# A change to a kernel

A Trainium2 kernel in raw Bass. Each change is traced through the code before it is run; then its result is given, and at the end why.

## The inputs

From the reference program:

~~~python
D_MODEL = 1024
BATCH = 1
SEQ = 1024
DEPTH = 1
HEAD_DIM = 64
SB_HEADS = 8
SWA_HEADS = 8
SWA_KV_HEADS = 2
SWA_GROUP = SWA_HEADS // SWA_KV_HEADS
D_SB = SB_HEADS * HEAD_DIM
D_SWA = SWA_HEADS * HEAD_DIM
D_SWA_KV = SWA_KV_HEADS * HEAD_DIM
D_MIX = D_SB + D_SWA
D_IN = 3 * D_SB + D_SWA + 2 * D_SWA_KV
Q_BLOCK = 128
WINDOW = 128
PEER_HEADS = 8
N_KEYS = 128
N_EXPERTS = N_KEYS * N_KEYS
PEER_TOPK = 16
D_KEY = 256
D_HALF = D_KEY // 2
TOKEN_CHUNK = 128
EPS = 1e-6
kernel_name = "hybrid_stickbreak_swa_peer_block"
_drawn_inputs = setup_inputs
def setup_inputs(seed: int = 0) -> dict:
    key = jax.random.key(seed)
    ks = jax.random.split(key, 14)
    f32 = jnp.float32
    L = DEPTH
    return {
        "x": jax.random.normal(ks[0], (BATCH, SEQ, D_MODEL), f32),
        "norm1_g": 1.0 + 0.02 * jax.random.normal(ks[1], (L, D_MODEL), f32),
        "w_in": jax.random.normal(ks[2], (L, D_MODEL, D_IN), f32) * D_MODEL ** -0.5,
        "sb_out_g": 1.0 + 0.02 * jax.random.normal(ks[3], (L, D_SB), f32),
        "swa_out_g": 1.0 + 0.02 * jax.random.normal(ks[4], (L, D_SWA), f32),
        "swa_sinks": 0.5 * jax.random.normal(ks[5], (L, SWA_HEADS), f32),
        "w_out": jax.random.normal(ks[6], (L, D_MIX, D_MODEL), f32) * D_MIX ** -0.5,
        "norm2_g": 1.0 + 0.02 * jax.random.normal(ks[7], (L, D_MODEL), f32),
        "peer_w_q": jax.random.normal(ks[8], (L, D_MODEL, PEER_HEADS * D_KEY), f32) * D_MODEL ** -0.5,
        "peer_keys1": jax.random.normal(ks[9], (L, PEER_HEADS, N_KEYS, D_HALF), f32) * D_HALF ** -0.5,
        "peer_keys2": jax.random.normal(ks[10], (L, PEER_HEADS, N_KEYS, D_HALF), f32) * D_HALF ** -0.5,
        "peer_u": jax.random.normal(ks[11], (L, N_EXPERTS, D_MODEL), f32) * D_MODEL ** -0.5,
        "peer_v": jax.random.normal(ks[12], (L, N_EXPERTS, D_MODEL), f32) * PEER_HEADS ** -0.5,
        "final_g": 1.0 + 0.02 * jax.random.normal(ks[13], (D_MODEL,), f32),
    }
def setup_inputs(seed=0):
    import zlib
    import numpy as np
    out = dict(_drawn_inputs(seed))
    spreads = {}
    factors = {'sb_out_g': 11.541,
     'swa_out_g': 37.359,
     'swa_sinks': 64.0,
     'norm2_g': 10.44,
     'final_g': 20.702}
    for name, (base, spread) in spreads.items():
        noise = np.random.default_rng([zlib.crc32(name.encode()), seed]).standard_normal(out[name].shape)
        drawn = base * np.exp(spread * noise) if base else spread * noise
        out[name] = __import__('jax').numpy.asarray(drawn.astype(out[name].dtype))
    for name, factor in factors.items():
        out[name] = (out[name] * factor).astype(out[name].dtype)
    return out
~~~

## The kernel

This version passes the check below. Parts that the changes do not touch are left out, as marked.

~~~python
from contextlib import ExitStack
import concourse.bass as bass
from concourse import mybir
F32 = mybir.dt.float32
I32 = mybir.dt.int32
U32 = mybir.dt.uint32
ALU = mybir.AluOpType
ACT = mybir.ActivationFunctionType
AX = mybir.AxisListType.X
P = 128
SEQ = 1024
D = 1024
TILES = SEQ // P
CH = D // P
HALF = 512
DH = 64
HEADS = 8
D_SB = HEADS * DH
KV = 2
GRP = HEADS // KV
D_IN = 3 * D_SB + HEADS * DH + 2 * KV * DH
COLS = 256
PH = 8
NK = 128
TOPK = 16
PICKS = PH * TOPK
SIDES = 2 * PH
# ... lines 28 to 36 left out
def bcast(ap, shape):
    return ap.to_broadcast(shape)
def constants(nc, ctx, sem):
    def sb(name, shape, dt=F32):
        return ctx.enter_context(nc.sbuf_tensor(name, shape, dt))
# ... lines 42 to 46 left out
    dist_i = sb("dist_i", [P, 2 * P], I32)
# ... lines 48 to 53 left out
    with nc.Block() as block:
# ... lines 55 to 73 left out
        def _(dve):
# ... lines 75 to 77 left out
            for h in range(HEADS):
                at = h // GRP * GRP + place4(h % GRP)
                nc.vector.tensor_scalar(bias[:, at, :], dist[:], -(2.0 ** -(8.0 * (h + 1) / HEADS)), None,
                                        ALU.mult).then_inc(slope_done, 1)
    return ident, tri, ones, bias, minus_half
def project(nc, sem, x, norm1_g, w_in, ident, minus_half, qk_t, sb_v, wq_t, wk_t, sw_v):
    groups = D_IN // COLS
    ring = 4
    XR = 4
    w_view = w_in.rearrange("(c p) n -> p c n", p=P)
    with ExitStack() as ctx:
# ... lines 89 to 91 left out
        w = ctx.enter_context(nc.sbuf_tensor("pj_w", [P, ring, CH, COLS], F32))
# ... lines 93 to 99 left out
        w_loaded = [sem(f"pj_w_in{s}") for s in range(ring)]
# ... lines 101 to 110 left out
        for g in range(groups):
            for j in range(2):
# ... lines 113 to 116 left out
                elif 3 * D_SB <= col < 3 * D_SB + HEADS * DH:
# ... lines 118 to 128 left out
        with nc.Block() as block:
            @block.sync
            def _(sp):
                with nc.allow_non_contiguous_dma(reason="one gain per feature, 4 KB in all"):
# ... lines 133 to 137 left out
                for g in range(groups):
                    if g >= ring:
                        sp.wait_ge(acc_full, ends[g - ring])
                    sp.dma_start(w[:, g % ring, :, :], w_view[:, :, g * COLS:(g + 1) * COLS]).then_inc(
                        w_loaded[g % ring], 16)
            @block.scalar
            def _(act):
# ... lines 145 to 150 left out
                for n, (_, _, _, _, dest, scale) in enumerate(units):
                    act.wait_ge(acc_full, n + 1)
                    width = dest.shape[-1]
                    nc.scalar.activation(dest, acc[:, n % 4, 0:width], ACT.Copy, scale=scale).then_inc(acc_read, 1)
# ... lines 155 to 160 left out
            def _(dve):
                def evacuate(t):
                    dve.wait_ge(turned, t + 1)
                    nc.vector.tensor_tensor(h_t[:, :, t * P:(t + 1) * P], tp[:, t % 2, :, :],
                                            bcast(g_t[:, :].unsqueeze(2), [P, CH, P]), ALU.mult).then_inc(ht_ready, 1)
                dve.wait_ge(g_in, 16)
                for t in range(TILES):
                    dve.wait_ge(squared, t + 1)
                    nc.vector.tensor_scalar(ms[:, t:t + 1], ss[:, t:t + 1], 1.0 / D, EPS, ALU.mult,
                                            ALU.add).then_inc(mean_done, 1)
                    dve.wait_ge(rstd_done, t + 1)
                    nc.vector.tensor_scalar(xn[:, t % 2, :], xs[:, t % XR, :], rstd[:, t:t + 1], None,
                                            ALU.mult).then_inc(normed, 1)
# ... lines 174 to 177 left out
            def _(pe):
# ... lines 179 to 186 left out
                for n, (g, kind, at, part, dest, _) in enumerate(units):
                    slot = w[:, g % ring, :, :]
                    if n == 0 or units[n - 1][0] != g:
                        pe.wait_ge(w_loaded[g % ring], 16 * (g // ring + 1))
                    if n >= 4:
                        pe.wait_ge(acc_read, n - 3)
                    for c in range(CH):
# ... lines 194 to 197 left out
                        elif kind == "t":
# ... lines 199 to 205 left out
def stick(nc, sem, tri, ones, qk_t, sb_v, mixed):
    steps = [(i, kb) for i in range(TILES) for kb in range(i, -1, -1)]
    W = HEADS * P
    with ExitStack() as ctx:
# ... lines 210 to 236 left out
        with nc.Block() as block:
# ... lines 238 to 270 left out
                    for h in range(HEADS):
                        last = nc.tensor.matmul(o[:, i % 2, h * DH:(h + 1) * DH],
                                                a[:, n % 2, place(h) * P:(place(h) + 1) * P],
                                                sb_v[:, kb, h * DH:(h + 1) * DH],
                                                start=kb == i and h == 0, stop=kb == 0,
                                                skip_group_check=True)
                    last.then_inc(pv_done, 1)
                scores(0)
                scores(1)
                for n in range(len(steps)):
                    if n + 2 < len(steps):
                        scores(n + 2)
                    suffix(n)
                    if n >= 1:
                        values(n - 1)
                values(len(steps) - 1)
            @block.scalar
            def _(act):
                def copy(n):
                    act.wait_ge(z_ready, n + 1)
                    if n >= 3:
                        act.wait_ge(diff_done, n - 2)
                    nc.scalar.activation(zs[:, n % 3, :], z[:, n % 2, :], ACT.Copy).then_inc(z_copied, 1)
                def log_terms(n):
                    act.wait_ge(abs_done, n + 1)
                    nc.scalar.activation(lsp[:, n % 2, :], lsp[:, n % 2, :], ACT.Exp, scale=-1.0).then_inc(exp_done, 1)
                    act.wait_ge(exp_done, n + 1)
                    nc.scalar.activation(lsp[:, n % 2, :], lsp[:, n % 2, :], ACT.Ln, bias=1.0).then_inc(log_done, 1)
                def weights(n):
                    i, kb = steps[n]
                    act.wait_ge(diff_done, n + 1)
# ... lines 302 to 307 stand in the diff
                for n in range(len(steps)):
                    if n + 2 < len(steps):
                        copy(n + 2)
                    if n + 1 < len(steps):
                        log_terms(n + 1)
                    weights(n)
            @block.vector
            def _(dve):
                def read_out(i):
                    dve.wait_ge(pv_done, (i + 1) * (i + 2) // 2)
                    nc.vector.tensor_copy(mixed[:, i, 0:D_SB], o[:, i % 2, :]).then_inc(o_read, 1)
                def magnitude(n):
                    dve.wait_ge(z_copied, n + 1)
                    if n >= 2:
                        dve.wait_ge(soft_done, n - 1)
                    nc.vector.scalar_tensor_tensor(out=lsp[:, n % 2, :], in0=zs[:, n % 3, :], scalar=-1.0,
                                                   in1=zs[:, n % 3, :], op0=ALU.mult, op1=ALU.max).then_inc(abs_done, 1)
                magnitude(0)
                magnitude(1)
                for n, (i, kb) in enumerate(steps):
                    dve.wait_ge(log_done, n + 1)
                    if n >= 2:
                        dve.wait_ge(sum_done, n - 1)
                    nc.vector.scalar_tensor_tensor(out=soft[:, n % 3, :], in0=zs[:, n % 3, :], scalar=0.0,
                                                   in1=lsp[:, n % 2, :], op0=ALU.max, op1=ALU.add).then_inc(soft_done, 1)
                    if n + 1 < len(steps) and is_sum(n + 1):
                        dve.wait_ge(soft_done, n + 1)
                        if is_sum(n):
                            dve.wait_ge(later_done, sums[n])
                        else:
                            dve.wait_ge(soft_cut, i + 1)
                        if n >= 1:
                            dve.wait_ge(sum_done, n)
                        nc.vector.tensor_tensor(later[:, (n + 1) % 2, :], carry_of(n), soft[:, n % 3, :],
                                                ALU.add).then_inc(later_done, 1)
# ... lines 343 to 347 left out
                    nc.vector.tensor_tensor(a[:, n % 2, :], zs[:, n % 3, :], csum[:, :], ALU.subtract).then_inc(diff_done, 1)
# ... lines 349 to 363 left out
def window(nc, sem, sinks, ident, bias, wq_t, wk_t, sw_v, mixed):
    steps = [(i, kv) for i in range(TILES) for kv in range(KV)]
    with ExitStack() as ctx:
# ... lines 367 to 396 left out
        with nc.Block() as block:
# ... lines 398 to 443 left out
            def _(dve):
                def soften(n):
# ... lines 446 to 453 left out
                    nc.vector.tensor_tensor(p[:, b, :, k0:], s[:, b, :, k0:], bias[:, kv * GRP:(kv + 1) * GRP, k0:],
                                            ALU.add).then_inc(biased, 1)
                    dve.wait_ge(biased, n + 1)
                    nc.vector.tensor_reduce(top[:, b, :], p[:, b, :, k0:], AX, ALU.max).then_inc(top_done, 1)
# ... lines 458 to 460 left out
                    nc.vector.tensor_scalar(neg[:, b, :], peak[:, b, :], -1.0, None, ALU.mult).then_inc(neg_done, 1)
                    nc.vector.tensor_tensor(sd[:, b, :], sk, peak[:, b, :], ALU.subtract).then_inc(neg_done, 1)
# ... lines 463 to 468 left out
                def finish(n):
# ... lines 470 to 472 left out
                    nc.vector.tensor_tensor(den[:, b, :], rs[:, b, :], es[:, b, :], ALU.add).then_inc(den_done, 1)
# ... lines 474 to 477 left out
                    dest = mixed[:, i, D_SB + kv * GRP * DH:D_SB + (kv + 1) * GRP * DH]
                    nc.vector.tensor_tensor(dest.rearrange("p (b a d) -> p a b d", a=2, d=DH),
                                            o[:, b, 0:GRP * DH].rearrange("p (a b d) -> p a b d", a=2, d=DH),
                                            bcast(rden[:, b, :].rearrange("p (a b) -> p a b", a=2).unsqueeze(3),
                                                  [P, 2, GRP // 2, DH]), ALU.mult).then_inc(o_read, 1)
# ... lines 483 to 496 left out
            def _(act):
                for n, (i, kv) in enumerate(steps):
# ... lines 499 to 502 left out
                    for g in range(GRP):
                        nc.scalar.activation(p[:, b, g, k0:], p[:, b, g, k0:], ACT.Exp, bias=neg[:, b, g:g + 1],
                                             accum_out=rs[:, b, g:g + 1])
                    nc.scalar.activation(es[:, b, :], sd[:, b, :], ACT.Exp).then_inc(p_ready, 1)
def mix(nc, sem, x, sb_g, sw_g, w_out, norm2_g, ident, minus_half, mixed, x1_dram, x2_dram, x2_t):
    with ExitStack() as ctx:
# ... lines 509 to 514 left out
        x1 = ctx.enter_context(nc.sbuf_tensor("mx_x1", [P, 2, D], F32))
        x2 = ctx.enter_context(nc.sbuf_tensor("mx_x2", [P, 2, D], F32))
# ... lines 517 to 543 left out
        with nc.Block() as block:
            def store(sp, t):
                sp.wait_ge(x1_ready, t + 1)
                sp.dma_start(x1_dram[t * P:(t + 1) * P, :], x1[:, t % 2, :]).then_inc(x1_out[t % 2], 16)
                sp.wait_ge(gained2, t + 1)
                sp.dma_start(x2_dram[t * P:(t + 1) * P, :], x2[:, t % 2, :]).then_inc(x2_out[t % 2], 16)
# ... lines 550 to 566 left out
            def _(act):
                for t in range(-1, TILES + 1):
# ... lines 569 to 577 left out
                    if 0 <= t < TILES:
# ... lines 579 to 582 left out
                        nc.scalar.activation(x2[:, t % 2, :], x1[:, t % 2, :], ACT.Square,
# ... lines 584 to 588 left out
            def _(dve):
                for t in range(-1, TILES):
                    if t + 1 < TILES:
# ... lines 592 to 596 left out
                        nc.vector.tensor_reduce(hs[:, 0, :], o3, AX, ALU.add).then_inc(sums, 1)
                        dve.wait_ge(sums, 2 * n + 1)
                        nc.vector.tensor_scalar(hs[:, 1, :], hs[:, 0, :], 1.0 / DH, EPS, ALU.mult, ALU.add).then_inc(sums, 1)
                        dve.wait_ge(head_rstd, n + 1)
                        nc.vector.tensor_tensor(o3, mixed[:, n, :].rearrange("p (h d) -> p h d", d=DH),
                                                bcast(hs[:, 2, :].unsqueeze(2), [P, NH, DH]), ALU.mult).then_inc(scaled, 1)
                    if t >= 0:
# ... lines 604 to 608 left out
                        nc.vector.tensor_tensor(x1[:, t % 2, :], y[:, t % 2, :], xr[:, t % 2, :], ALU.add).then_inc(x1_ready, 1)
                        dve.wait_ge(squared2, t + 1)
                        nc.vector.tensor_scalar(rs[:, 1, t:t + 1], rs[:, 0, t:t + 1], 1.0 / D, EPS, ALU.mult,
                                                ALU.add).then_inc(mean2, 1)
                        dve.wait_ge(rstd2, t + 1)
                        nc.vector.tensor_scalar(x2[:, t % 2, :], x1[:, t % 2, :], rs[:, 2, t:t + 1], None,
                                                ALU.mult).then_inc(scaled2, 1)
            @block.gpsimd
            def _(pool):
                pool.wait_ge(g_in, 48)
                for t in range(-1, TILES):
                    if t + 1 < TILES:
# ... lines 621 to 624 left out
                        nc.gpsimd.tensor_tensor(on[:, n % 2, :], on[:, n % 2, :], g1[:], ALU.mult).then_inc(gained, 1)
                    if t >= 0:
# ... lines 627 to 630 left out
                        nc.gpsimd.tensor_tensor(x2[:, t % 2, :], x2[:, t % 2, :], g2[:], ALU.mult).then_inc(gained2, 1)
            @block.tensor
            def _(pe):
                for t in range(-1, TILES + 1):
# ... lines 635 to 654 left out
                    if t - 1 >= 0:
# ... lines 656 to 658 left out
                        for c in range(CH):
                            last = nc.tensor.transpose(tp2[:, c, :], x2[:, (t - 1) % 2, c * P:(c + 1) * P], ident[:])
                        last.then_inc(turned2, 1)
def key_scores(nc, sem, w_q, keys1, keys2, ident, x2_t, score_dram):
    ring = 3
    w_view = w_q.rearrange("(c p) n -> p c n", p=P)
    with ExitStack() as ctx:
        keys = ctx.enter_context(nc.sbuf_tensor("ks_keys", [P, SIDES, P], F32))
        keys_t = ctx.enter_context(nc.sbuf_tensor("ks_keys_t", [P, SIDES, NK], F32))
        w = ctx.enter_context(nc.sbuf_tensor("ks_w", [P, ring, CH, COLS], F32))
# ... lines 669 to 674 left out
        w_loaded = [sem(f"ks_w_in{k}") for k in range(ring)]
# ... lines 676 to 681 left out
        stored = [sem(f"ks_stored{k}") for k in range(4)]
# ... lines 683 to 686 left out
        with nc.Block() as block:
            @block.sync
            def _(sp):
                sp.dma_start(side_view[:, :, 0, :], keys1.rearrange("h n d -> n h d")).then_inc(keys_in, 16)
                sp.dma_start(side_view[:, :, 1, :], keys2.rearrange("h n d -> n h d")).then_inc(keys_in, 16)
                for g in range(groups):
                    if g >= ring:
                        sp.wait_ge(s_ready, 4 * (g - ring + 1))
                    sp.dma_start(w[:, g % ring, :, :], w_view[:, :, g * COLS:(g + 1) * COLS]).then_inc(
                        w_loaded[g % ring], 16)
            @block.gpsimd
            def _(pool):
                for n, (b, hf) in enumerate(units):
                    pool.wait_ge(s_read, n + 1)
                    pool.dma_start(score_view[:, 4 * hf:4 * hf + 4, b, :], out[:, n % 4, :, :]).then_inc(stored[n % 4], 16)
                for k in range(4):
                    pool.wait_ge(stored[k], 16 * (len(units) // 4))
# ... lines 704 to 711 left out
            def _(dve):
# ... lines 713 to 715 left out
                for n in range(len(units)):
                    dve.wait_ge(s_ready, n + 1)
                    if n >= 4:
                        dve.wait_ge(stored[n % 4], 16 * (n // 4))
                    nc.vector.tensor_copy(out[:, n % 4, :, :], s[:, n % 2, :, :]).then_inc(s_read, 1)
            @block.tensor
            def _(pe):
# ... lines 723 to 730 left out
                def query(n):
                    b, hf = units[n]
                    g = b * P // COLS
                    if n % 4 == 0:
                        pe.wait_ge(w_loaded[g % ring], 16 * (g // ring + 1))
                    if n >= 2:
                        pe.wait_ge(qt_ready, n - 1)
                    for c in range(CH):
                        last = nc.tensor.matmul(q[:, n % 2, :], w[:, g % ring, c, (b % 2) * P:(b % 2 + 1) * P],
# ... lines 740 to 748 left out
                                                start=True, stop=True)
                    last.then_inc(s_ready, 1)
                query(0)
                for n in range(len(units)):
                    if n + 1 < len(units):
                        query(n + 1)
                    score(n)
def experts(nc, sem, ident, score_dram, x1_dram, x2_dram, peer_u, peer_v, final_g, out):
    RG = 8
    GROUPS = PICKS // RG
    score_t = score_dram.rearrange("(t p) n -> t p n", p=P)
    x1_v = x1_dram.rearrange("(t p) n -> t p n", p=P)
    x2_v = x2_dram.rearrange("(t p) n -> t p n", p=P)
    out_v = out.rearrange("(t p) n -> t p n", p=P)
    with ExitStack() as ctx:
        def sb(name, shape, dt=F32):
            return ctx.enter_context(nc.sbuf_tensor(name, shape, dt))
        u = sb("ex_u", [P, RG, D])
        v = sb("ex_v", [P, RG, D])
        diag = sb("ex_diag", [P, RG, P])
        sc = sb("ex_sc", [P, SIDES, NK])
        left = sb("ex_left", [P, SIDES, NK])
        cand = sb("ex_cand", [P, PH, TOPK, TOPK])
        cleft = sb("ex_cleft", [P, PH, TOPK, TOPK])
        half_v = sb("ex_half_v", [P, SIDES, TOPK])
        half_i = sb("ex_half_i", [P, SIDES, TOPK], U32)
        half_f = sb("ex_half_f", [P, SIDES, TOPK])
        best = sb("ex_best", [P, PH, TOPK])
        pos = sb("ex_pos", [P, PH, TOPK], U32)
        part_i = sb("ex_part_i", [P, 2, PICKS], U32)
        part_f = sb("ex_part_f", [P, 2, PICKS])
# ... lines 780 to 793 stand in the diff
        hid = sb("ex_hid", [P, PICKS])
        ga = sb("ex_ga", [P, 4, PICKS])
        wt = sb("ex_wt", [P, PICKS])
        x1 = sb("ex_x1", [P, D])
        y = sb("ex_y", [P, D])
        ysq = sb("ex_ysq", [P, D])
        gf = sb("ex_gf", [P, D])
        fs = sb("ex_fs", [P, 8])
        acc = ctx.enter_context(nc.psum_tensor("ex_acc", [P, D], F32))
        setup = sem("ex_setup")
        gf_in = sem("ex_gf_in")
        sc_in = sem("ex_sc_in")
        x1_in = sem("ex_x1_in")
        x2_in = sem("ex_x2_in")
        stored = sem("ex_stored")
        u_full = [sem(f"ex_u_full{k}") for k in range(RG)]
        v_full = [sem(f"ex_v_full{k}") for k in range(RG)]
        u_free = sem("ex_u_free")
        v_free = sem("ex_v_free")
# ... lines 813 to 819 stand in the diff
        act_done = sem("ex_act")
        exp_asked = sem("ex_exp_asked")
        gelu_asked = sem("ex_gelu_asked")
        gelu_done = sem("ex_gelu_done")
        wt_ready = sem("ex_wt_ready")
        diag_ready = sem("ex_diag_ready")
        y_ready = sem("ex_y_ready")
        y_squared = sem("ex_y_squared")
        root_asked = sem("ex_root_asked")
        root_done = sem("ex_root_done")
        y_free = sem("ex_y_free")
        y_done = sem("ex_y_done")
        tick = sem("ex_tick")
        def hold(engine, signal, value):
            engine.wait_ge(signal, value)
            engine.sem_inc(tick, 1)
        with nc.Block() as block:
            @block.sync
            def _(sp):
                sp.sem_inc(y_free, 1)
                sp.dma_start(gf[:], final_g.partition_broadcast(P)).then_inc(gf_in, 16)
# ... lines 841 to 856 stand in the diff
            @block.gpsimd
            def _(pool):
                nc.gpsimd.iota(ramp_i[:], pattern=[[1, TOPK]], base=0, channel_multiplier=0).then_inc(setup, 1)
                nc.gpsimd.memset(zero_i[:], 0).then_inc(setup, 1)
# ... lines 861 to 871 stand in the diff
                            hold(pool, free, at + k + 1)
# ... lines 873 to 887 stand in the diff
                def link(ins, base):
# ... lines 889 to 895 stand in the diff
                    link(nc.vector.drain(), base)
                    for b in range(SIDES):
# ... lines 898 to 903 stand in the diff
                    for b in range(SIDES):
                        last = nc.vector.max_index(half_i[:, b, 8:16], half_v[:, b, 8:16], left[:, b, :])
                    link(last, base)
                    link(nc.vector.tensor_copy(half_f[:], half_i[:]), base)
                    for h in range(PH):
                        last = nc.vector.tensor_tensor(
# ... lines 910 to 917 stand in the diff
                    for h in range(PH):
# ... lines 919 to 924 stand in the diff
                    for h in range(PH):
                        last = nc.vector.max_index(pos[:, h, 8:16], best[:, h, 8:16], flat2[h])
                    link(last, base)
                    pos_flat = pos[:].rearrange("p h k -> p (h k)")
# ... lines 929 to 955 stand in the diff
                    for k in range(RG):
                        dve.wait_ge(u_full[k], 16 * (t * GROUPS + j + 1))
                        nc.vector.tensor_tensor_reduce(out=prod[:], in0=u[:, k, :], in1=x2[:], scale=1.0, scalar=0.0,
                                                       op0=ALU.mult, op1=ALU.add,
                                                       accum_out=dots[:, k:k + 1]).then_inc(u_free, 1)
                        dve.wait_ge(u_free, at + RG + k + 1)
                    nc.vector.tensor_copy(hid[:, bass.ds(j * RG, RG)], dots[:]).then_inc(dot_done, 1)
                    hold(dve, dot_done, t * GROUPS + j + 1)
                def weigh(t, base, has_prev):
                    nc.vector.tensor_tensor(ga[:, 0, :], hid[:], hid[:], ALU.mult).then_inc(hid_ready, 1)
                    dve.wait_ge(hid_ready, t + 1)
                    link(nc.vector.tensor_scalar(ga[:, 1, :], ga[:, 0, :], GELU_A, 1.0, ALU.mult, ALU.add), base)
                    link(nc.vector.tensor_tensor(ga[:, 0, :], ga[:, 1, :], hid[:], ALU.mult), base)
                    nc.vector.tensor_scalar(ga[:, 2, :], ga[:, 0, :], -50.0, None, ALU.max).then_inc(gelu_asked, 1)
                    dve.wait_ge(gelu_done, t + 1)
                    link(nc.vector.tensor_scalar(ga[:, 1, :], ga[:, 3, :], 1.0, None, ALU.add), base)
                    link(nc.vector.reciprocal(ga[:, 0, :], ga[:, 1, :]), base)
# ... lines 973 to 979 stand in the diff
                    dve.wait_ge(x1_in, 16 * (t + 1))
                    dve.wait_ge(y_free, t + 1)
                    nc.vector.tensor_tensor(y[:], acc[:], x1[:], ALU.add).then_inc(y_ready, 1)
                    dve.wait_ge(y_squared, t + 1)
                    nc.vector.tensor_scalar(fs[:, 1:2], fs[:, 0:1], 1.0 / D, EPS, ALU.mult, ALU.add).then_inc(root_asked, 1)
                    dve.wait_ge(root_done, 2 * (t + 1))
                    link(nc.vector.tensor_tensor(fs[:, 4:5], fs[:, 3:4], fs[:, 1:2], ALU.mult), base)
                    link(nc.vector.tensor_tensor(fs[:, 5:6], fs[:, 4:5], fs[:, 3:4], ALU.mult), base)
                    link(nc.vector.tensor_scalar(fs[:, 6:7], fs[:, 5:6], -0.5, 1.5, ALU.mult, ALU.add), base)
                    link(nc.vector.tensor_tensor(fs[:, 7:8], fs[:, 6:7], fs[:, 3:4], ALU.mult), base)
                    link(nc.vector.tensor_scalar(y[:], y[:], fs[:, 7:8], None, ALU.mult), base)
                    nc.vector.tensor_tensor(y[:], y[:], gf[:], ALU.mult).then_inc(y_done, 1)
                dve.wait_ge(setup, 2)
# ... lines 993 to 1009 stand in the diff
                probe = len_of_tile()
                with dve.Fori(1, TILES - 1) as t:
                    tile(t, (t - 1) * probe + after_first, False, True)
                assert steps[0] == probe
                steps[0] = 0
                base = after_first + (TILES - 2) * probe
                tile(TILES - 1, base, True, True)
                finish(TILES - 1, base)
            @block.scalar
# ... lines 1019 to 1025 stand in the diff
                def square(t):
                    act.wait_ge(y_ready, t + 1)
                    nc.scalar.activation(ysq[:], y[:], ACT.Square, accum_out=fs[:, 0:1]).then_inc(y_squared, 1)
                    act.wait_ge(root_asked, t + 1)
# ... lines 1030 to 1055 stand in the diff
                def group(t, j, first, last):
                    at = t * PICKS + j * RG
                    for k in range(RG):
                        pe.wait_ge(v_full[k], 16 * (t * GROUPS + j + 1))
                        pe.wait_ge(diag_ready, at + k + 1)
                        for hf in range(2):
                            ins = nc.tensor.matmul(acc[:, hf * HALF:(hf + 1) * HALF], diag[:, k, :],
                                                   v[:, k, hf * HALF:(hf + 1) * HALF],
                                                   start=first and k == 0, stop=last and k == RG - 1)
                        ins.then_inc(v_free, 1)
                def tile(t):
                    group(t, 0, True, False)
                    with pe.Fori(1, GROUPS - 1) as j:
                        group(t, j, False, False)
                    group(t, GROUPS - 1, False, True)
                tile(0)
                with pe.Fori(1, TILES) as t:
                    pe.wait_ge(y_ready, t)
                    tile(t)
def len_of_tile():
    return 6 + 5 + (10 + 2 + 2 * 3 + 2 + 3)
def build(nc, x, norm1_g, w_in, sb_out_g, swa_out_g, swa_sinks, w_out, norm2_g, peer_w_q, peer_keys1, peer_keys2,
          peer_u, peer_v, final_g, out):
    x1_dram = nc.dram_tensor("x1_scratch", (SEQ, D), F32, kind="Internal").ap()
    x2_dram = nc.dram_tensor("x2_scratch", (SEQ, D), F32, kind="Internal").ap()
    score_dram = nc.dram_tensor("score_scratch", (SEQ, SIDES * NK), F32, kind="Internal").ap()
    with ExitStack() as ctx:
        def sem(name):
            return ctx.enter_context(nc.semaphore(name))
        ident, tri, ones, bias, minus_half = constants(nc, ctx, sem)
        with ExitStack() as held:
            mixed = held.enter_context(nc.sbuf_tensor("mixed", [P, TILES, D], F32))
# ... lines 1088 to 1101 left out
        experts(nc, sem, ident, score_dram, x1_dram, x2_dram, peer_u, peer_v, final_g, out)
_INS = ["x", "norm1_g", "w_in", "sb_out_g", "swa_out_g", "swa_sinks", "w_out", "norm2_g", "peer_w_q", "peer_keys1",
        "peer_keys2", "peer_u", "peer_v", "final_g"]
# ... lines 1105 to 1121 left out
~~~

## The check

Each version is built for the chip and then run in the instruction-level simulator with its race detector on. The run must end, and the outputs must be finite and agree with the reference within bounds. A version can fail by a data race, a semaphore race, a deadlock, NaN or inf, wrong values, a read of memory that it has not written, or a refusal by the build. The simulator fills memory that was never written with NaN and refuses most reads of bytes that still belong to an earlier tile.

## Change 1, to the kernel above

~~~diff
--- before.py
+++ after.py
@@ -302,6 +302,7 @@
                     if kb == i:
                         act.wait_ge(diff_cut, i + 1)
                     nc.scalar.activation(a[:, n % 2, :], a[:, n % 2, :], ACT.Exp).then_inc(a_ready, 1)
+                nc.scalar.preload_act_table_set("natural_log_exp_and_others")
                 copy(0)
                 copy(1)
                 log_terms(0)
@@ -780,14 +781,17 @@
         hit = sb("ex_hit", [P, PICKS, TOPK])
         row = sb("ex_row", [P, 2, PICKS])
         index_f = sb("ex_index_f", [P, PICKS])
-        index = sb("ex_index", [P, 2, PICKS], I32)
-        gate = sb("ex_gate", [P, 2, PICKS])
+        index = sb("ex_index", [P, PICKS], I32)
+        index_ut = sb("ex_index_ut", [P, PICKS], I32)
+        index_vt = sb("ex_index_vt", [P, PICKS], I32)
+        gate_e = sb("ex_gate_e", [P, PICKS])
+        gates = sb("ex_gates", [P, 2, PICKS])
         gsum = sb("ex_gsum", [P, 2, PH])
         ramp_i = sb("ex_ramp_i", [P, TOPK], I32)
         ramp = sb("ex_ramp", [P, TOPK])
         index_u = sb("ex_index_u", [P, 2, RG], I32)
         index_v = sb("ex_index_v", [P, 2, RG], I32)
-        zero_i = sb("ex_zero_i", [P, RG], I32)
+        zero_i = sb("ex_zero_i", [P, PICKS], I32)
         x2 = sb("ex_x2", [P, D])
         prod = sb("ex_prod", [P, D])
         dots = sb("ex_dots", [P, RG])
@@ -813,7 +817,7 @@
         iu_ready = sem("ex_iu_ready")
         iv_ready = sem("ex_iv_ready")
         picked = sem("ex_picked")
-        indexed = sem("ex_indexed")
+        index_moved = sem("ex_index_moved")
         chain = sem("ex_chain")
         dot_done = sem("ex_dot")
         hid_ready = sem("ex_hid_ready")
@@ -841,16 +845,28 @@
                 sp.dma_start(sc[:].rearrange("p b n -> p (b n)"), score_t[0]).then_inc(sc_in, 16)
                 sp.dma_start(x2[:], x2_v[0]).then_inc(x2_in, 16)
                 sp.dma_start(x1[:], x1_v[0]).then_inc(x1_in, 16)
-                with sp.Fori(0, TILES - 1) as t:
-                    sp.wait_ge(picked, t + 1)
-                    sp.dma_start(sc[:].rearrange("p b n -> p (b n)"), score_t[bass.ds(t + 1, 1)].squeeze(0)).then_inc(sc_in, 16)
-                    sp.wait_ge(hid_ready, t + 1)
-                    sp.dma_start(x2[:], x2_v[bass.ds(t + 1, 1)].squeeze(0)).then_inc(x2_in, 16)
-                    sp.wait_ge(y_done, t + 1)
-                    sp.dma_start(out_v[bass.ds(t, 1)].squeeze(0), y[:]).then_inc(stored, 16)
-                    sp.dma_start(x1[:], x1_v[bass.ds(t + 1, 1)].squeeze(0)).then_inc(x1_in, 16)
-                    sp.wait_ge(stored, 16 * (t + 1))
+                def load_scores(t):
+                    sp.wait_ge(picked, t)
+                    sp.dma_start(sc[:].rearrange("p b n -> p (b n)"), score_t[bass.ds(t, 1)].squeeze(0)).then_inc(sc_in, 16)
+                def load_x2(t):
+                    sp.wait_ge(hid_ready, t)
+                    sp.dma_start(x2[:], x2_v[bass.ds(t, 1)].squeeze(0)).then_inc(x2_in, 16)
+                def turn_over(t):
+                    sp.wait_ge(y_done, t)
+                    sp.dma_start(out_v[bass.ds(t - 1, 1)].squeeze(0), y[:]).then_inc(stored, 16)
+                    sp.dma_start(x1[:], x1_v[bass.ds(t, 1)].squeeze(0)).then_inc(x1_in, 16)
+                    sp.wait_ge(stored, 16 * t)
                     sp.sem_inc(y_free, 1)
+                load_scores(1)
+                load_scores(2)
+                load_x2(1)
+                with sp.Fori(1, TILES - 2) as t:
+                    load_scores(t + 2)
+                    load_x2(t + 1)
+                    turn_over(t)
+                load_x2(TILES - 1)
+                turn_over(TILES - 2)
+                turn_over(TILES - 1)
                 sp.wait_ge(y_done, TILES)
                 sp.dma_start(out_v[TILES - 1], y[:]).then_inc(stored, 16)
                 sp.wait_ge(stored, 16 * TILES)
@@ -861,11 +877,11 @@
                 pool.sem_inc(u_free, RG)
                 pool.sem_inc(v_free, RG)
                 pool.wait_ge(setup, 2)
-                def gathers(t, j, half, table, ring, stage, full, free, ready):
+                def gathers(t, j, half, table, ring, tile_index, stage, full, free, ready):
                     at = t * PICKS + j * RG
                     pool.wait_ge(free, at + 1)
-                    nc.gpsimd.tensor_tensor(stage[:, half, :], index[:, bass.ds(t % 2, 1), bass.ds(j * RG, RG)].squeeze(1),
-                                            zero_i[:], ALU.add).then_inc(ready, 1)
+                    nc.gpsimd.tensor_tensor(stage[:, half, :], tile_index[:, bass.ds(j * RG, RG)],
+                                            zero_i[:, 0:RG], ALU.add).then_inc(ready, 1)
                     hold(pool, ready, t * GROUPS + j + 1)
                     for k in range(RG):
                         if k >= 1:
@@ -873,15 +889,26 @@
                         nc.gpsimd.indirect_dma_start(
                             out=ring[:, k, :], out_offset=None, in_=table,
                             in_offset=bass.IndirectOffsetOnAxis(ap=stage[:, half, k:k + 1], axis=0)).then_inc(full[k], 16)
-                with pool.Fori(0, TILES) as t:
-                    hold(pool, picked, t + 1)
+                def copy_index(dest, source, value):
+                    nc.gpsimd.tensor_tensor(dest[:], source[:], zero_i[:], ALU.add).then_inc(index_moved, 1)
+                    hold(pool, index_moved, value)
+                pool.wait_ge(picked, 1)
+                copy_index(index_ut, index, 1)
+                with pool.Fori(0, GROUPS // 2) as pair:
+                    for half in range(2):
+                        gathers(0, 2 * pair + half, half, peer_u, u, index_ut, index_u, u_full, u_free, iu_ready)
+                with pool.Fori(0, TILES - 1) as t:
+                    copy_index(index_vt, index_ut, 2 * t + 2)
+                    hold(pool, picked, t + 2)
+                    copy_index(index_ut, index, 2 * t + 3)
                     with pool.Fori(0, GROUPS // 2) as pair:
                         for half in range(2):
-                            gathers(t, 2 * pair + half, half, peer_u, u, index_u, u_full, u_free, iu_ready)
-                    with pool.Fori(0, GROUPS // 2) as pair:
-                        for half in range(2):
-                            gathers(t, 2 * pair + half, half, peer_v, v, index_v, v_full, v_free, iv_ready)
-                    pool.sem_inc(indexed, 1)
+                            gathers(t, 2 * pair + half, half, peer_v, v, index_vt, index_v, v_full, v_free, iv_ready)
+                            gathers(t + 1, 2 * pair + half, half, peer_u, u, index_ut, index_u, u_full, u_free, iu_ready)
+                copy_index(index_vt, index_ut, 2 * TILES)
+                with pool.Fori(0, GROUPS // 2) as pair:
+                    for half in range(2):
+                        gathers(TILES - 1, 2 * pair + half, half, peer_v, v, index_vt, index_v, v_full, v_free, iv_ready)
             @block.vector
             def _(dve):
                 steps = [0]
@@ -889,7 +916,7 @@
                     steps[0] += 1
                     ins.then_inc(chain, 1)
                     hold(dve, chain, base + steps[0])
-                def pick(t, base):
+                def pick_half_first(t, base):
                     hold(dve, sc_in, 16 * (t + 1))
                     for b in range(SIDES):
                         nc.vector.max(half_v[:, b, 0:8], sc[:, b, :])
@@ -898,6 +925,7 @@
                         nc.vector.max_index(half_i[:, b, 0:8], half_v[:, b, 0:8], sc[:, b, :])
                         last = nc.vector.match_replace(left[:, b, :], half_v[:, b, 0:8], sc[:, b, :], LOWEST)
                     link(last, base)
+                def pick_half_second(t, base):
                     for b in range(SIDES):
                         last = nc.vector.max(half_v[:, b, 8:16], left[:, b, :])
                     link(last, base)
@@ -910,8 +938,10 @@
                             cand[:, h, :, :], bcast(half_v[:, 2 * h, :].unsqueeze(2), [P, TOPK, TOPK]),
                             bcast(half_v[:, 2 * h + 1, :].unsqueeze(1), [P, TOPK, TOPK]), ALU.add)
                     link(last, base)
-                    flat = [cand[:, h, :, :].rearrange("p a b -> p (a b)") for h in range(PH)]
-                    flat2 = [cleft[:, h, :, :].rearrange("p a b -> p (a b)") for h in range(PH)]
+                flat = [cand[:, h, :, :].rearrange("p a b -> p (a b)") for h in range(PH)]
+                g3 = gate_e[:].rearrange("p (h k) -> p h k", h=PH)
+                flat2 = [cleft[:, h, :, :].rearrange("p a b -> p (a b)") for h in range(PH)]
+                def pick_first(t, base):
                     for h in range(PH):
                         last = nc.vector.max(best[:, h, 0:8], flat[h])
                     link(last, base)
@@ -919,6 +949,7 @@
                         nc.vector.max_index(pos[:, h, 0:8], best[:, h, 0:8], flat[h])
                         last = nc.vector.match_replace(flat2[h], best[:, h, 0:8], flat[h], LOWEST)
                     link(last, base)
+                def pick_second(t, base):
                     for h in range(PH):
                         last = nc.vector.max(best[:, h, 8:16], flat2[h])
                     link(last, base)
@@ -929,27 +960,32 @@
                     nc.vector.tensor_scalar(part_i[:, 0, :], pos_flat, 4, None, ALU.logical_shift_right)
                     link(nc.vector.tensor_scalar(part_i[:, 1, :], pos_flat, 15, None, ALU.bitwise_and), base)
                     link(nc.vector.tensor_copy(part_f[:], part_i[:]), base)
+                    nc.vector.tensor_tensor(g3, best[:], bcast(best[:, :, 0:1], [P, PH, TOPK]),
+                                            ALU.subtract).then_inc(exp_asked, 1)
+                def pick_rows(side, base):
                     halves = half_f[:].rearrange("p (h s) k -> p s h k", s=2)
-                    for side in range(2):
-                        link(nc.vector.tensor_tensor(hit[:], bcast(part_f[:, side, :].unsqueeze(2), [P, PICKS, TOPK]),
-                                                     bcast(ramp[:].unsqueeze(1), [P, PICKS, TOPK]), ALU.is_equal), base)
-                        for h in range(PH):
-                            hh = hit[:, h * TOPK:(h + 1) * TOPK, :]
-                            last = nc.vector.tensor_tensor(hh, hh, bcast(halves[:, side, h, :].unsqueeze(1),
-                                                                         [P, TOPK, TOPK]), ALU.mult)
-                        link(last, base)
-                        link(nc.vector.tensor_reduce(row[:, side, :], hit[:], AX, ALU.add), base)
+                    link(nc.vector.tensor_tensor(hit[:], bcast(part_f[:, side, :].unsqueeze(2), [P, PICKS, TOPK]),
+                                                 bcast(ramp[:].unsqueeze(1), [P, PICKS, TOPK]), ALU.is_equal), base)
+                    for h in range(PH):
+                        hh = hit[:, h * TOPK:(h + 1) * TOPK, :]
+                        last = nc.vector.tensor_tensor(hh, hh, bcast(halves[:, side, h, :].unsqueeze(1),
+                                                                     [P, TOPK, TOPK]), ALU.mult)
+                    link(last, base)
+                    link(nc.vector.tensor_reduce(row[:, side, :], hit[:], AX, ALU.add), base)
+                def pick_gates(t, base):
                     link(nc.vector.scalar_tensor_tensor(out=index_f[:], in0=row[:, 0, :], scalar=float(NK),
                                                         in1=row[:, 1, :], op0=ALU.mult, op1=ALU.add), base)
-                    link(nc.vector.tensor_copy(index[:, bass.ds(t % 2, 1), :].squeeze(1), index_f[:]), base)
-                    g3 = gate[:, 0, :].rearrange("p (h k) -> p h k", h=PH)
-                    nc.vector.tensor_tensor(g3, best[:], bcast(best[:, :, 0:1], [P, PH, TOPK]),
-                                            ALU.subtract).then_inc(exp_asked, 1)
+                    if not isinstance(t, int):
+                        hold(dve, index_moved, 2 * t - 1)
+                    elif t >= 1:
+                        dve.wait_ge(index_moved, 2 * t - 1)
+                    link(nc.vector.tensor_copy(index[:], index_f[:]), base)
                     hold(dve, act_done, t + 1)
                     link(nc.vector.tensor_reduce(gsum[:, 0, :], g3, AX, ALU.add), base)
                     link(nc.vector.reciprocal(gsum[:, 1, :], gsum[:, 0, :]), base)
-                    link(nc.vector.tensor_tensor(gate[:, 1, :].rearrange("p (h k) -> p h k", h=PH), g3,
-                                                 bcast(gsum[:, 1, :].unsqueeze(2), [P, PH, TOPK]), ALU.mult), base)
+                    link(nc.vector.tensor_tensor(
+                        gates[:, bass.ds(t % 2, 1), :].rearrange("p one (h k) -> p (one h) k", h=PH), g3,
+                        bcast(gsum[:, 1, :].unsqueeze(2), [P, PH, TOPK]), ALU.mult), base)
                     dve.sem_inc(picked, 1)
                 def dot_group(t, j):
                     at = t * PICKS + j * RG
@@ -973,7 +1009,7 @@
                     link(nc.vector.tensor_tensor(ga[:, 1, :], ga[:, 0, :], hid[:], ALU.mult), base)
                     if has_prev:
                         hold(dve, diag_ready, t * PICKS)
-                    link(nc.vector.tensor_tensor(wt[:], ga[:, 1, :], gate[:, 1, :], ALU.mult), base)
+                    link(nc.vector.tensor_tensor(wt[:], ga[:, 1, :], gates[:, bass.ds(t % 2, 1), :].squeeze(1), ALU.mult), base)
                     dve.sem_inc(wt_ready, 1)
                 def finish(t, base):
                     dve.wait_ge(v_free, (t + 1) * PICKS + RG)
@@ -993,17 +1029,40 @@
                 nc.vector.tensor_copy(ramp[:], ramp_i[:]).then_inc(setup, 1)
                 dve.wait_ge(setup, 3)
                 dve.wait_ge(gf_in, 16)
-                pick(0, 0)
-                first = steps[0]
+                def dot_pair(t, pair):
+                    for half in range(2):
+                        dot_group(t, 2 * pair + half)
                 def tile(t, base, last_tile, has_prev):
                     hold(dve, x2_in, 16 * (t + 1))
-                    with dve.Fori(0, GROUPS) as j:
-                        dot_group(t, j)
+                    if last_tile:
+                        with dve.Fori(0, GROUPS // 2) as pair:
+                            dot_pair(t, pair)
+                    else:
+                        dot_pair(t, 0)
+                        pick_half_first(t + 1, base)
+                        dot_pair(t, 1)
+                        pick_half_second(t + 1, base)
+                        dot_pair(t, 2)
+                        pick_first(t + 1, base)
+                        dot_pair(t, 3)
+                        pick_second(t + 1, base)
+                        dot_pair(t, 4)
+                        pick_rows(0, base)
+                        dot_pair(t, 5)
+                        pick_rows(1, base)
+                        dot_pair(t, 6)
+                        pick_gates(t + 1, base)
+                        dot_pair(t, 7)
                     weigh(t, base, has_prev)
                     if has_prev:
                         finish(t - 1, base)
-                    if not last_tile:
-                        pick(t + 1, base)
+                pick_half_first(0, 0)
+                pick_half_second(0, 0)
+                pick_first(0, 0)
+                pick_second(0, 0)
+                pick_rows(0, 0)
+                pick_rows(1, 0)
+                pick_gates(0, 0)
                 tile(0, 0, False, False)
                 after_first = steps[0]
                 steps[0] = 0
@@ -1019,7 +1078,7 @@
             def _(act):
                 def gate_exp(t):
                     act.wait_ge(exp_asked, t + 1)
-                    nc.scalar.activation(gate[:, 0, :], gate[:, 0, :], ACT.Exp).then_inc(act_done, 1)
+                    nc.scalar.activation(gate_e[:], gate_e[:], ACT.Exp).then_inc(act_done, 1)
                 def gelu_exp(t):
                     act.wait_ge(gelu_asked, t + 1)
                     nc.scalar.activation(ga[:, 3, :], ga[:, 2, :], ACT.Exp, scale=-2.0 * GELU_C).then_inc(gelu_done, 1)
@@ -1030,26 +1089,30 @@
                     nc.scalar.activation(fs[:, 2:3], fs[:, 1:2], ACT.Ln).then_inc(root_done, 1)
                     act.wait_ge(root_done, 2 * t + 1)
                     nc.scalar.activation(fs[:, 3:4], fs[:, 2:3], ACT.Exp, scale=-0.5).then_inc(root_done, 1)
-                def diagonals(t):
-                    act.wait_ge(wt_ready, t + 1)
-                    with act.Fori(0, GROUPS) as j:
+                def diagonals(t, first, last):
+                    with act.Fori(first, last) as j:
                         at = t * PICKS + j * RG
                         for k in range(RG):
                             act.wait_ge(v_free, at + k + 1)
                             nc.scalar.activation(diag[:, k, :], ident[:], ACT.Copy,
                                                  scale=wt[:, bass.ds(j * RG + k, 1)]).then_inc(diag_ready, 1)
+                def tile(t, last_pick, has_prev):
+                    gelu_exp(t)
+                    if has_prev:
+                        square(t - 1)
+                    act.wait_ge(wt_ready, t + 1)
+                    diagonals(t, 0, ASKED)
+                    if not last_pick:
+                        gate_exp(t + 2)
+                    diagonals(t, ASKED, GROUPS)
+                ASKED = GROUPS // 2 + 2
                 gate_exp(0)
-                gelu_exp(0)
                 gate_exp(1)
-                diagonals(0)
-                with act.Fori(1, TILES - 1) as t:
-                    gelu_exp(t)
-                    square(t - 1)
-                    gate_exp(t + 1)
-                    diagonals(t)
-                gelu_exp(TILES - 1)
-                square(TILES - 2)
-                diagonals(TILES - 1)
+                tile(0, False, False)
+                with act.Fori(1, TILES - 2) as t:
+                    tile(t, False, True)
+                tile(TILES - 2, True, True)
+                tile(TILES - 1, True, True)
                 square(TILES - 1)
             @block.tensor
             def _(pe):
~~~

### Trace

1. Hunks in order.
 - `stick`, ScalarE: adds `preload_act_table_set("natural_log_exp_and_others")`.
 - Buffers: `index` loses its pair dimension; `index_ut`, `index_vt`, `gate_e`, `gates` are new; `zero_i` grows to 128 columns.
 - Semaphores: `indexed` becomes `index_moved`.
 - SP: loads are split into `load_scores`, `load_x2`, `turn_over`.
 - Pool: index copies; the v gathers of tile t alternate with the u gathers of tile t+1.
 - DVE: `pick` is cut into seven parts, placed between dot pairs; gates are double-buffered.
 - ScalarE: `gate_exp(t + 2)` sits between diagonal groups 9 and 10 (`ASKED = 10`).

2. Preload: it touches no tensor and no semaphore. The set holds both exp and ln, as the Trainium skill's ScalarE page lists. That the builder has this method is not shown; nothing printed speaks against it.

3. Space: 128 more columns of index, 128 more of gate and 120 of `zero_i` add about 1.5 KiB per partition. u and v take 64 KiB; sc, left, cand, cleft and hit take 40; the rest is some 40. This is far below 208 KiB.

4. Does the chain count still agree? Per pick: `pick_half_first` links 2 (drain, replace), `pick_half_second` 4, `pick_first` 2, `pick_second` 4 (max, index, part_i, part_f), `pick_rows` 3 twice, `pick_gates` 5 (index_f, index, gsum, reciprocal, gates). The sum is 23. `weigh` gives 6 and `finish` 5, so 34, and `len_of_tile` is 11 + 23 = 34. The first tile ends at 23 + 23 + 6 = 52, taken by `after_first = steps[0]`. Tile 1 has base 52, tile 6 base 52 + 5*34, tile 7 base 52 + 6*34. The assert and the waits agree.

5. `index` handover. Pool first does `pool.wait_ge(picked, 1)` and `copy_index(index_ut, index, 1)`. DVE increments `picked` only after the hold on its last chained write, so the bytes are written. In loop trip s the values are 2s+2 for vt and 2s+3 for ut: s=0 gives 2, 3; s=3 gives 8, 9; s=6 gives 14, 15; the final copy is 16 = 2*TILES. DVE, before overwriting `index` for tile t, waits for 2t-1: t=1 waits 1, t=2 waits 3, t=7 waits 13, which is the s=5 copy, taking tile 6. The copy of the previous tile is therefore always complete. Only Pool increments this semaphore, and each copy is held before the next, so no different increments can meet a wait.

6. Could `index_ut` be overwritten while gathers need it? Each group's `tensor_tensor` into `stage` is held on `ready`; the DMAs read `stage`, not `index_ut`. By the copy in trip s all sixteen u groups have been staged, and the vt copy is held before the ut copy. The Pool core warning about consecutive instructions is met by these holds. Stage half reuse: group j writes after `free >= at + 1`; with the initial 8 this means group j-1's slot 0 has been consumed, hence all of group j-2. Alternating the tables leaves each table's own sequence intact.

7. Operands on Pool: int32 add of two SBUF inputs, [128,128] for copies and [128,8] for stages with `zero_i[:, 0:RG]`. The memset of all of `zero_i` precedes `pool.wait_ge(setup, 2)`. Legal and written.

8. Gates. `pick_gates(t + 1)` writes slot (t+1)%2 during tile t, before `weigh(t)` reads slot t%2. Tile 0: slot 0 came from the initial pick, slot 1 is written, slot 0 is read. Tile 1: slot 0 is rewritten after `weigh(0)` read it behind a link. The output view `p (one h) k` is [128, 8, 16], merging a size-1 dimension, matching `g3`.

9. `gate_e`: DVE writes with `exp_asked`, ScalarE runs Exp in place after `exp_asked >= t + 1`, and DVE reads after `act_done >= t + 1`. The next DVE write comes after those reads are linked. ScalarE issues gate_exp 0, 1, then 2 in tile 0, t+2 for t=1..5 giving 3..7, and none in tiles 6 and 7. All eight occur in order.

10. Splitting the pick: can a dot group damage intermediates? `dot_group` writes prod, dots and hid only; picks use half_v, left, cand, best, pos, part, hit and row. `half_f`, read by `pick_rows`, is rewritten only in the next `pick_half_second`. None overlaps. `hid` is read in `weigh` behind a hold or link before the next tile's dots.

11. SP. Before the loop: scores 1 (picked 1), scores 2 (picked 2, reached in tile 0 before its last dot pair), x2 1 (hid_ready 1). Trip t=1: scores 3 (picked 3, tile 1), x2 2 (hid_ready 2), turn_over 1 (y_done 1, from `finish(0)` at the end of tile 1). Trip t=5: scores 7, x2 6, turn_over 5. The tail does x2 7, turn_over 6 and 7, then the last store. Each of these waits (`picked`, `hid_ready`, `y_done`) comes from DVE work that needs only loads issued earlier: tile 1 needs sc_in 48 (scores 2) and x2_in 32 (x2 1). `picked >= t` also means sc was fully read, and `hid_ready` that x2 was.

12. Deadlock through Pool alternation? u(1,j) is issued after v(0,j), which needs PE done with slot 0 of v(0,j-1), which needs diagonals(0,j-1). ScalarE blocks after diagonal group 9 on `exp_asked` 3, raised by `pick_second(2)` after dot pair 3, that is after u groups 0 to 7. u(1,7) needs v(0,7), PE group 6 and diagonal 6, below 10, so the request arrives. The gate exp then runs and diagonals 10 to 15 follow. `pick_gates(2)` sits after pair 6: u(1,13) needs diagonal 12, which follows the gate exp already granted. No cycle.

13. Remaining orders in tile 1. `gelu_exp(1)` follows all diagonals(0); those need v(0) through group 14 consumed, and Pool issues v(0,15) before u(1,15). `weigh(1)` holds `diag_ready` 128 before rewriting wt. `finish(0)` waits `v_free` 136, then raises y_ready 1; ScalarE's `square(0)` meets it, and DVE had already raised wt_ready without needing the square. PE waits y_ready 1 before tile 1's matmuls, so acc is not overwritten while read.

14. Start and end. Pool trip s holds picked s+2; `pick_gates(s + 1)` needs u(s,0..13), issued earlier. Tile 0: u(0) runs alone, act_done 2 comes from `gate_exp(1)`, which precedes tile(0). Tile 7: DVE loops eight pairs; Pool trip 6 supplies u(7) beside v(6); ScalarE diagonals(6) needs no pick. Then v(7) runs with diagonals(7), and `finish(7)` waits v_free 8*128+8.

15. Closure order in Python: `ASKED` is assigned before `tile` is called; `flat`, `g3` and `flat2` before the picks run; `dot_pair` before `tile`. No remaining printed use of `indexed`, `gate` or the old `first` is seen.

16. Weighing: no fault found. The riskiest new access is Pool's copy from the single `index` against DVE's rewrite; `hold(dve, index_moved, 2 * t - 1)` closes it. The mid-diagonal gate exp is closed by group 6 being below ASKED. Residual doubt lies with the preload method and the rearranged dynamic slice. The forecast is a pass.

Verdict before the run: it passes the check (chance of passing: 85 in 100).

### Result

The version passed the check.

## Why change 1 passed

A near version deadlocked:

~~~text
DeadlockException: Deadlock detected!
simulate(): machine quiescent with 5 timeline(s) still parked — deadlock:
  Core 0: DVE waits for SP, SP waits for DVE.
  The program has branches, so an instruction said to be still to come may never run.
  Core 0: DVE is stuck at I-6577 (EventSemaphore, just before kernel.py:910): ex_sc_in (Sem193) is 32 and must be >= 48. SP I-4942 (DMACopy, kernel.py:850) adds 16 on each pass of its loop, and SP is stuck in that loop at I-8848.
[cut]
~~~

From that version to this one:

~~~diff
--- before.py
+++ after.py
@@ -846,14 +846,26 @@
                 sp.dma_start(x2[:], x2_v[0]).then_inc(x2_in, 16)
                 sp.dma_start(x1[:], x1_v[0]).then_inc(x1_in, 16)
-                with sp.Fori(0, TILES - 1) as t:
-                    sp.wait_ge(picked, t + 1)
-                    sp.dma_start(sc[:].rearrange("p b n -> p (b n)"), score_t[bass.ds(t + 1, 1)].squeeze(0)).then_inc(sc_in, 16)
-                    sp.wait_ge(hid_ready, t + 1)
-                    sp.dma_start(x2[:], x2_v[bass.ds(t + 1, 1)].squeeze(0)).then_inc(x2_in, 16)
-                    sp.wait_ge(y_done, t + 1)
-                    sp.dma_start(out_v[bass.ds(t, 1)].squeeze(0), y[:]).then_inc(stored, 16)
-                    sp.dma_start(x1[:], x1_v[bass.ds(t + 1, 1)].squeeze(0)).then_inc(x1_in, 16)
-                    sp.wait_ge(stored, 16 * (t + 1))
+                def load_scores(t):
+                    sp.wait_ge(picked, t)
+                    sp.dma_start(sc[:].rearrange("p b n -> p (b n)"), score_t[bass.ds(t, 1)].squeeze(0)).then_inc(sc_in, 16)
+                def load_x2(t):
+                    sp.wait_ge(hid_ready, t)
+                    sp.dma_start(x2[:], x2_v[bass.ds(t, 1)].squeeze(0)).then_inc(x2_in, 16)
+                def turn_over(t):
+                    sp.wait_ge(y_done, t)
+                    sp.dma_start(out_v[bass.ds(t - 1, 1)].squeeze(0), y[:]).then_inc(stored, 16)
+                    sp.dma_start(x1[:], x1_v[bass.ds(t, 1)].squeeze(0)).then_inc(x1_in, 16)
+                    sp.wait_ge(stored, 16 * t)
                     sp.sem_inc(y_free, 1)
+                load_scores(1)
+                load_scores(2)
+                load_x2(1)
+                with sp.Fori(1, TILES - 2) as t:
+                    load_scores(t + 2)
+                    load_x2(t + 1)
+                    turn_over(t)
+                load_x2(TILES - 1)
+                turn_over(TILES - 2)
+                turn_over(TILES - 1)
                 sp.wait_ge(y_done, TILES)
                 sp.dma_start(out_v[TILES - 1], y[:]).then_inc(stored, 16)
~~~

The riskiest place is the sync queue, which runs in order and whose loads the vector engine now needs earlier. During tile 1 that engine reaches `pick_half_first(2, base)`, whose `hold(dve, sc_in, 16 * (t + 1))` asks for 48. Only at the end of tile 1 does `finish(0, base)` raise `y_done` to 1.

In the near version, loop trip 0 loads scores 1, bringing `ex_sc_in` to 32, then stops at `sp.wait_ge(y_done, t + 1)`, that is 1. Scores 2 belong to trip 1, behind that wait. So the vector engine waits for 48, and the sync queue for a `y_done` that comes later on the vector engine. The message prints exactly `ex_sc_in` at 32 with 48 required. It does not name the wait behind I-8848; by the code it is `y_done`, the first wait of loop trip 0 that is not yet met.

In this version `load_scores(2)` stands before the loop, behind only `sp.wait_ge(picked, t)` with 2, which `pick_gates(1)` raises inside tile 0. In trip t, `load_scores(t + 2)` and `load_x2(t + 1)` precede `turn_over(t)`. The deciding rule, that a needed load must not queue behind a wait its consumer satisfies later, follows from the code and the message. The pass settles nothing about the chip.

The trace in hindsight. The forecast was right. Step 11 decided it: it lists scores 2 before the loop, gets `y_done` 1 "from `finish(0)` at the end of tile 1", and matches tile 1's need of `sc_in` 48 to an earlier load. Step 16 ranks the `index` rewrite as riskiest, while the near run broke at the scores load that step 11 had closed. Recounted: 23 links per pick, 34 per tile, base 52, and `index_moved` ending at 16 all hold. The result settles the doubts about `preload_act_table_set` and the dynamic slice of `gates`: the build accepted both. Steps 2 and 16 had left these to the builder.

To carry over. When work for the next tile is moved earlier on a consumer, follow the in-order load queue and check that no load the consumer now needs stands behind a wait that the consumer meets only later.
